# A change to a kernel

A Trainium2 kernel in raw Bass. Each change is traced through the code before it is run; then its result is given, and at the end why.

## The inputs

From the reference program:

~~~python
D_MODEL = 1024
BATCH = 1
SEQ = 1024
DEPTH = 1
DEC_BATCH = 1
DEC_SEQ = 64
PAST_LEN = 256
CHUNK = 64
Q_BLOCK = 128
N_HEADS = 8
HEAD_DIM = 64
ATTN_WIDTH = N_HEADS * HEAD_DIM
N_IDX_HEADS = 8
IDX_DIM = 64
TOPK_MAX = 256
GMLP_GROUPS = 4
GMLP_GROUP_DIM = 128
GMLP_WIDTH = GMLP_GROUPS * GMLP_GROUP_DIM
GMLP_CHUNK = 128
MIX_WIDTH = ATTN_WIDTH + GMLP_WIDTH
IN_SIZES = (ATTN_WIDTH, ATTN_WIDTH, ATTN_WIDTH, N_IDX_HEADS * IDX_DIM, IDX_DIM, N_IDX_HEADS, GMLP_WIDTH, GMLP_WIDTH)
IN_WIDTH = sum(IN_SIZES)
N_MEM = 256
MEM_HEADS = 4
MEM_HEAD_DIM = 128
MEM_WIDTH = MEM_HEADS * MEM_HEAD_DIM
D_FF = 4 * D_MODEL
EPS = 1e-6
LN_EPS = 1e-5
kernel_name = "hybrid_dsa_gmlp_stream_step"
_drawn_inputs = setup_inputs
def setup_inputs(seed: int = 0) -> dict:
    key = jax.random.key(seed)
    ks = jax.random.split(key, 32)
    f32 = jnp.float32
    nrm = lambda k, shape, scale: (jax.random.normal(k, shape, f32) * scale)
    gain = lambda k, shape: 1.0 + 0.01 * jax.random.normal(k, shape, f32)
    return {
        "x_prompt": nrm(ks[0], (BATCH, SEQ, D_MODEL), 1.0),
        "x_sample": nrm(ks[1], (DEC_BATCH, DEC_SEQ, D_MODEL), 1.0),
        "cache_attn_k": nrm(ks[2], (DEPTH, DEC_BATCH, PAST_LEN, N_HEADS, HEAD_DIM), 1.0),
        "cache_attn_v": nrm(ks[3], (DEPTH, DEC_BATCH, PAST_LEN, N_HEADS, HEAD_DIM), 1.0),
        "cache_idx_k": nrm(ks[4], (DEPTH, DEC_BATCH, PAST_LEN, IDX_DIM), 1.0),
        "cache_mem_k": nrm(ks[5], (DEPTH, DEC_BATCH, N_MEM, MEM_HEADS, MEM_HEAD_DIM), 1.0),
        "cache_mem_v": nrm(ks[6], (DEPTH, DEC_BATCH, N_MEM, MEM_HEADS, MEM_HEAD_DIM), 1.0),
        "mem_prompt": nrm(ks[7], (BATCH, N_MEM, D_MODEL), 1.0),
        "g_mix_pre": gain(ks[8], (DEPTH, D_MODEL)),
        "w_in": nrm(ks[9], (DEPTH, D_MODEL, IN_WIDTH), D_MODEL ** -0.5),
        "ln_gmlp_g": gain(ks[10], (DEPTH, GMLP_WIDTH)),
        "ln_gmlp_b": nrm(ks[11], (DEPTH, GMLP_WIDTH), 0.02),
        "w_s": nrm(ks[12], (DEPTH, GMLP_GROUPS, GMLP_CHUNK, GMLP_CHUNK), GMLP_CHUNK ** -0.5),
        "b_s": nrm(ks[13], (DEPTH, GMLP_GROUPS, GMLP_CHUNK), 0.1),
        "w_o": nrm(ks[14], (DEPTH, MIX_WIDTH, D_MODEL), MIX_WIDTH ** -0.5),
        "g_mix_post": gain(ks[15], (DEPTH, D_MODEL)),
        "g_mem_kv": gain(ks[16], (DEPTH, D_MODEL)),
        "w_mk": nrm(ks[17], (DEPTH, D_MODEL, MEM_WIDTH), D_MODEL ** -0.5),
        "w_mv": nrm(ks[18], (DEPTH, D_MODEL, MEM_WIDTH), D_MODEL ** -0.5),
        "g_mem_pre": gain(ks[19], (DEPTH, D_MODEL)),
        "w_mq": nrm(ks[20], (DEPTH, D_MODEL, MEM_WIDTH), D_MODEL ** -0.5),
        "w_mo": nrm(ks[21], (DEPTH, MEM_WIDTH, D_MODEL), MEM_WIDTH ** -0.5),
        "g_mem_post": gain(ks[22], (DEPTH, D_MODEL)),
        "g_ffn_pre": gain(ks[23], (DEPTH, D_MODEL)),
        "w1": nrm(ks[24], (DEPTH, D_MODEL, D_FF), D_MODEL ** -0.5),
        "w2": nrm(ks[25], (DEPTH, D_FF, D_MODEL), D_FF ** -0.5),
        "g_ffn_post": gain(ks[26], (DEPTH, D_MODEL)),
    }
def setup_inputs(seed=0):
    import zlib
    import numpy as np
    out = dict(_drawn_inputs(seed))
    spreads = {}
    factors = {'ln_gmlp_g': 5.442,
     'ln_gmlp_b': 2.755,
     'g_mix_post': 7.839,
     'g_mem_kv': 5.705,
     'g_mem_pre': 8.0,
     'g_mem_post': 8.0,
     'g_ffn_pre': 8.0,
     'g_ffn_post': 8.0}
    for name, (base, spread) in spreads.items():
        noise = np.random.default_rng([zlib.crc32(name.encode()), seed]).standard_normal(out[name].shape)
        drawn = base * np.exp(spread * noise) if base else spread * noise
        out[name] = jnp.asarray(drawn.astype(out[name].dtype))
    for name, factor in factors.items():
        out[name] = (out[name] * factor).astype(out[name].dtype)
    return out
~~~

## The kernel

This version passes the check below. Parts that the changes do not touch are left out, as marked.

~~~python
import concourse.bass as bass
from concourse import mybir
from contextlib import ExitStack
F32 = mybir.dt.float32
F32R = mybir.dt.float32r
BF16 = mybir.dt.bfloat16
I32 = mybir.dt.int32
ALU = mybir.AluOpType
ACT = mybir.ActivationFunctionType
AX = mybir.AxisListType
P = 128
D = 1024
KD = D // P
SEQ, DEC, PAST = 1024, 64, 256
T = SEQ + DEC
NP = SEQ // P
NT = NP + 1
# ... lines 18 to 34 left out
LIM = [P * (i + 1) for i in range(NP)] + [SKEYS]
# ... lines 36 to 38 left out
STACKS_BEHIND = 4 * ((NP + 3) * P + (MCOLS - SKEYS) + 3 * DEC)
# ... lines 40 to 43 left out
def rows_of(t):
    return DEC if t == NP else P
# ... lines 46 to 50 left out
    def put(self, name, shape, dtype=F32):
# ... lines 52 to 99 left out
    def wait(self, pe, n, off=0):
# ... lines 101 to 106 left out
def gemm_features(c, pe, slot, bank, width=P, w=None, blocks=range(len(TB))):
    w = w or c.w
    for k in range(KD):
        for n, (part, x) in enumerate(((w.hi, c.hth), (w.hi, c.htl), (w.lo, c.hth))):
            for b in blocks:
                o, size = TB[b]
                last = pe.matmul(c.ps[0:width, bank + b, 0:size], part[:, slot, k * width:(k + 1) * width],
# ... lines 114 to 133 left out
def norm_inputs(c, m):
# ... lines 135 to 151 left out
    def src(t):
        if t < NP:
            return c.x_prompt[0, tok(t), :]
        return c.x_sample[0, :, :] if t == NP else c.mem_prompt[0, (t - NT) * P:(t - NT + 1) * P, :]
# ... lines 156 to 245 left out
def index_scores(c, m):
# ... lines 247 to 265 left out
    with nc.Block() as block:
        @block.sync
        def _(sync):
# ... lines 269 to 272 left out
            sync.dma_start(c.o_ikp[0, 0].rearrange("(t p) e -> p t e", p=P), ikn[:, 0:NP, 0:HD]).then_inc(stores, 16)
            sync.dma_start(c.o_iks[0, 0], ikn[0:DEC, NP, 0:HD]).then_inc(stores, 16)
# ... lines 275 to 339 left out
        def _(dve):
# ... lines 341 to 353 left out
            dve.tensor_scalar(iws[:, 0:NP, :], ikn[:, 0:NP, HD:IKW], scale, None, ALU.mult).then_inc(iws_done, 1)
            dve.tensor_scalar(iws[0:DEC, NP, :], ikn[0:DEC, NP, HD:IKW], scale, None, ALU.mult).then_inc(iws_done, 1)
# ... lines 356 to 369 left out
        def _(pe):
# ... lines 371 to 382 left out
            def mkv_matmul(u, i):
                out, mt, k, part = u // 2, u % 2, i // 3, i % 3
# ... lines 385 to 389 left out
                x, w = ((c.mth, c.w.hi), (c.mtl, c.w.hi), (c.mth, c.w.lo))[part]
# ... lines 391 to 400 left out
            for t in range(NT):
                r = rows_of(t)
                col = t * P if t < NP else SEQ + PAST
# ... lines 404 to 408 left out
            for u, (i, h) in enumerate(units):
# ... lines 410 to 412 left out
                k0 = 0 if i < NP else SEQ
# ... lines 414 to 465 left out
def project_select(c, m, scratch, stacks):
# ... lines 467 to 472 left out
    INITS = NP + NP - (NS - 1)
# ... lines 474 to 498 left out
    def store_to(kind, t):
# ... lines 500 to 502 left out
        return (o[0][0, 0, tok(t)] if t < NP else o[1][0, 0]).rearrange("t h d -> t (h d)")
    with nc.Block() as block:
        @block.sync
        def _(sync):
# ... lines 507 to 511 left out
            for n in range(AHEAD, NW):
# ... lines 513 to 522 left out
                for e in store_range:
                    kind, t = nat[e]
                    if kind == "z" and t < NP:
# ... lines 526 to 563 left out
        def _(act):
# ... lines 565 to 589 left out
            for e, (kind, t) in enumerate(nat):
# ... lines 591 to 593 left out
                if (kind, t) == ("v", NP):
# ... lines 595 to 613 left out
        def _(pe):
# ... lines 615 to 641 left out
            for e, (kind, t) in enumerate(nat):
# ... lines 643 to 645 left out
                if kind == "k":
                    if t == 0:
                        pe.wait_ge(feat_done, evac[8])
                    col = t * P if t < NP else SEQ + PAST
# ... lines 650 to 660 left out
                if (kind, t) == ("v", NP):
# ... lines 662 to 672 left out
        def _(dve):
# ... lines 674 to 678 left out
            for i in reversed(range(NP)):
# ... lines 680 to 686 left out
                    dve.memset(late, MASKED).then_inc(init_done, 1)
                inits += 1
            for t, v in ((cand, 0), (bits[:, 0:1], -1), (bits[:, 1:2], 1 << 30), (count, 0.0), (want, float(TOPK_P))):
                dve.memset(t[:] if t in (cand, count, want) else t, v).then_inc(init_done, 1)
                inits += 1
            dve.wait_ge(init_done, inits)
            dve.memset(want[:, NS - 1:NS], float(TOPK_S)).then_inc(init_done, 1)
            dve.wait_ge(init_done, inits + 1)
            def count_reaching(i, op, high_half=False, out=junk):
                for j in range(NS):
                    if j >= 2:
                        dve.wait_ge(counted, NS * i + (j - 1))
                    sc = score(j)
                    if high_half:
                        o = MOFF[SEL[j]] - MOFF[SEL[0]]
                        sc = high[0:rows_of(SEL[j]), o:o + LIM[SEL[j]]]
                    dve.tensor_scalar(out[0:sc.shape[0], j % 2, 0:sc.shape[1]], sc, col(cand, j).bitcast(F32), None, op, ALU.add,
                                      accum_out=col(count, j)).then_inc(counted, 1)
                dve.wait_ge(counted, NS * i + NS)
            def next_candidate(i):
                dve.tensor_tensor(short[:], count[:], want[:], ALU.is_lt).then_inc(short_done, 1)
                dve.wait_ge(short_done, i + 1)
                dve.tensor_scalar(toggle[:], short[:], bits[:, 0:1], None, ALU.mult).then_inc(toggle_done, 1)
                dve.wait_ge(toggle_done, i + 1)
                dve.scalar_tensor_tensor(out=cand[:], in0=toggle[:], scalar=bits[:, 1:2], in1=cand[:],
                                         op0=ALU.bitwise_xor, op1=ALU.bitwise_xor).then_inc(cand_done, 1)
                dve.wait_ge(cand_done, i + 1)
            count_reaching(0, ALU.is_ge, out=high_junk)
            next_candidate(0)
            dve.memset(bits[:, 0:1], 1 << 30).then_inc(bits_done, 1)
            dve.memset(bits[:, 1:2], 1 << 29).then_inc(bits_done, 1)
            dve.wait_ge(bits_done, 2)
            dve.wait_ge(high_done, NS)
            for first, end in ((1, HIGH), (HIGH, 32)):
                with dve.Fori(first, end) as i:
                    count_reaching(i, ALU.is_ge, end == HIGH, high_junk if end == HIGH else junk)
                    next_candidate(i)
                    dve.tensor_scalar(bits[:], bits[:], 1, None, ALU.logical_shift_right).then_inc(bits_done, 1)
                    dve.wait_ge(bits_done, i + 2)
                if end == HIGH:
                    dve.sem_inc(high_used, 1)
            count_reaching(32, ALU.is_gt)
            dve.tensor_tensor(need[:], want[:], count[:], ALU.subtract).then_inc(sel_step, 1)
            dve.wait_ge(sel_step, 1)
            steps = 1
            for j in range(NS):
                sc = score(j)
                r, n = sc.shape
                thr = col(cand, j).bitcast(F32)
                def step(ins):
                    ins.then_inc(sel_step, 1)
                    dve.wait_ge(sel_step, steps + 1)
                    return steps + 1
                steps = step(dve.tensor_scalar(same[0:r, 0:n], sc, thr, None, ALU.is_equal))
                steps = step(dve.tensor_tensor_scan(rank[0:r, 0:n], same[0:r, 0:n], same[0:r, 0:n], 0.0, ALU.add, ALU.max))
                steps = step(dve.scalar_tensor_tensor(out=same[0:r, 0:n], in0=rank[0:r, 0:n], scalar=col(need, j), in1=same[0:r, 0:n],
                                                      op0=ALU.is_le, op1=ALU.mult))
                steps = step(dve.scalar_tensor_tensor(out=rank[0:r, 0:n], in0=sc, scalar=thr, in1=same[0:r, 0:n],
                                                      op0=ALU.is_gt, op1=ALU.add))
                steps = step(dve.tensor_scalar(sc, rank[0:r, 0:n], -MASKED, MASKED, ALU.mult, ALU.add))
            dve.wait_ge(ln_in, 48)
            for t in range(NT):
                r = rows_of(t)
                dve.wait_ge(mixed, t + 1)
                s = ps[:, t % 4, :].rearrange("p (g i) -> p g i", g=NG)[:, :, 0:r]
                dve.tensor_tensor(s, s, bsb[:, :, 0:r], ALU.add).then_inc(biased, 1)
                dve.wait_ge(biased, t + 1)
                u = c.cat[:, NG:2 * NG, tok(t)]
                dve.tensor_tensor(u, s, u, ALU.mult).then_inc(gated, 1)
                if t == NT - 2:
                    stacks.hi.wait(dve, 0, 3)
                    for n in range(3):
                        stacks.make_lo(dve, 0, 0, n)
    c.w.end(NW)
def attend_heads(c, m, stacks):
    nc, ps, sem = c.nc, c.ps, c.sem
    pts_out, gate = sem("h_pts_out"), stacks.gate
    kh, kl, qs, stack_hi, stack_lo = stacks.kh, stacks.kl, stacks.qs, stacks.hi, stacks.lo
    vs = m.put("h_v", [P, NP + 3, P])
    pt = m.put("h_pt", [P, MCOLS - SKEYS])
    pts = m.put("h_pts", [P, 3, DEC])
    assert m.at == stacks.at
    m.at = stacks.end
    LAG, BUFS = 2, 3
    sm = m.put("h_s", [P, BUFS, SEQ])
    mx, nm, su, rc = (m.put("h_" + n, [P, 4]) for n in ("mx", "nm", "su", "rc"))
    U = 2 * NT
    groups = [[list(range(a, min(a + 4, i + 1))) for a in range(0, i + 1, 4)] for i in range(NP)] + [[[0, 1, 2]]]
    uses = [sum(len(g) for g in groups[:i]) for i in range(NT + 1)]
    PER = uses[NT]
    OUTS, LEAVES = NP // 2 + 1, 3
    qk_done, masked, nm_done, exp_done, rc_done, scaled = (Loop(sem("h_" + n), U) for n in ("qk_done", "masked", "nm_done", "exp_done", "rc_done", "scaled"))
    tr_done, tr_out = (Loop(sem("h_" + n), 2 * PER) for n in ("tr_done", "tr_out"))
    pv_done = Loop(sem("h_pv_done"), 2 * OUTS)
    pv_out = Loop(sem("h_pv_out"), 2 * LEAVES)
    v_in = Loop(sem("h_v_in"), 48)
    wo_in, wo_hi, wo_lo = Loop(sem("h_wo_in"), 16), Loop(sem("h_wo_hi"), 1), Loop(sem("h_wo_lo"), 1)
    loops = [qk_done, masked, nm_done, exp_done, rc_done, scaled, tr_done, tr_out, pv_done, pv_out, v_in, wo_in, wo_hi, wo_lo]
    def turn(u):
        return u // NT * PER + uses[u % NT]
    def every_pair(eng, pair):
        pair(0, FIRST)
        with eng.Fori(1, NG) as p:
            pair(p, MIDDLE)
        pair(NG, REST)
    FIRST, MIDDLE, REST = range(3)
    def due(part, u):
        return u < 0 if part == REST else u < U and (u >= 0 or part == MIDDLE)
    def iterations(part):
        return range(LAG + 2 if part == REST else U)
    def outputs_due(part, u, after):
        return [(hh, i) for hh in (-1, 0, 1) for i in (1, 3, 5, 7, NP) if u == NT * hh + i + after + (1 if i == 1 else 0) and due(part, NT * hh + i)]
    def sample_out(hh):
        return ps[0:HD, 2 * ((hh * NT + NP) % 2) + 1, 0:DEC]
    with nc.Block() as block:
        @block.sync
        def _(sync):
            for s in loops:
                sync.sem_inc(s.sem, s.base)
            with sync.Fori(0, NG) as p:
                pv_done.wait(sync, p, 0)
                cols = bass.ds(p * P, P)
                sync.dma_start(vs[:, 0:NP, :], c.o_vp[0, 0].rearrange("(t p) h d -> p t (h d)", p=P)[:, :, cols]).then_inc(v_in.sem, 16)
                sync.dma_start(vs[:, NP:NP + 2, :], c.cache_attn_v[0, 0].rearrange("(t p) h d -> p t (h d)", p=P)[:, :, cols]).then_inc(v_in.sem, 16)
                sync.dma_start(vs[0:DEC, NP + 2, :], c.o_vs[0, 0].rearrange("t h d -> t (h d)")[:, cols]).then_inc(v_in.sem, 16)
                wo_lo.wait(sync, p, 0)
                sync.dma_start(c.w.raw[:, 1, :], c.w_o[0, bass.ds(p * P, P), :]).then_inc(wo_in.sem, 16)
        @block.scalar
        def _(act):
            def leave(p, u):
                hh, i = u // NT, u % NT
                pv_done.wait(act, p, OUTS * (hh - 1) + i // 2 + 1)
                for n, blocks in enumerate(groups[i]):
                    q = turn(u) + n
                    b = 4 + q % 2
                    tr_done.wait(act, p, q + 1)
                    k = len(blocks)
                    if i < NP:
                        act.activation(pt[:, MOFF[i] + blocks[0] * P:MOFF[i] + (blocks[0] + k) * P], ps[:, b, 0:k * P], ACT.Copy).then_inc(tr_out.sem, 1)
                    else:
                        act.activation(pts[:, 0:2, :], ps[:, b, 0:2 * DEC].rearrange("p (k q) -> p k q", k=2), ACT.Copy).then_inc(pts_out, 1)
                        act.activation(pts[0:DEC, 2, :], ps[0:DEC, b, 2 * DEC:3 * DEC], ACT.Copy).then_inc(tr_out.sem, 1)
            def outputs(p, hh, x):
                h = 64 * (hh % 2)
                cat = c.cat[h:h + 64, bass.ds(p if hh >= 0 else p - 1, 1), :].rearrange("a b n -> a (b n)")
                pv_done.wait(act, p, OUTS * hh + (2 * x + 2 if x < 2 else OUTS))
                if x < 2:
                    act.activation(cat[:, 512 * x:512 * x + 512], ps[0:HD, 6 + x, :], ACT.Copy).then_inc(pv_out.sem, 1)
                else:
                    act.activation(cat[:, SEQ:T], sample_out(hh), ACT.Copy).then_inc(pv_out.sem, 1)
            def pair(p, part):
                for u in iterations(part):
                    if 1 <= u <= 3 and part != REST:
                        if u == 1:
                            qk_done.wait(act, p, 0)
                            act.sem_inc(gate, 1)
                        stacks.make_hi(p, 1, u - 1, lambda out, x: act.activation(out, x, ACT.Copy))
                    if due(part, u - LAG):
                        leave(p, u - LAG)
                    for hh, i in outputs_due(part, u, LAG + 2):
                        if i in (3, 7, NP):
                            outputs(p, hh, (3, 7, NP).index(i))
                    if part != REST:
                        i = u % NT
                        r = rows_of(i)
                        s = sm[0:r, u % BUFS, 0:LIM[i]]
                        nm_done.wait(act, p, u + 1)
                        act.activation(s, s, ACT.Exp, scale=HD ** -0.5, bias=nm[0:r, u % BUFS:u % BUFS + 1],
                                       accum_out=su[0:r, u % BUFS:u % BUFS + 1]).then_inc(exp_done.sem, 1)
            every_pair(act, pair)
        @block.gpsimd
        def _(pool):
            def split(p):
                tile = bass.ds(p, 1)
                raw = c.w.raw[:, 1:2, :]
                wo_in.wait(pool, p, 16)
                stack_lo.wait(pool, p, 6)
                pool.sem_inc(gate, 1)
                pool.tensor_copy(c.w.hi[:, tile, :], raw).then_inc(wo_hi.sem, 1)
                wo_hi.wait(pool, p, 1)
                pool.sem_inc(gate, 1)
                pool.tensor_tensor(c.w.lo[:, tile, :], raw, c.w.hi[:, tile, :].bitcast(F32), ALU.subtract).then_inc(wo_lo.sem, 1)
                wo_lo.wait(pool, p, 1)
            with pool.Fori(1, NG) as p:
                stacks.make_los(pool, p - 1, 1)
                split(p - 1)
                qk_done.wait(pool, p, NT - U)
                stacks.make_his(pool, p, 0)
                stacks.make_los(pool, p, 0)
            stacks.make_los(pool, NG - 1, 1)
            split(NG - 1)
        @block.vector
        def _(dve):
            def pair(p, part):
                for u in range(1) if part == REST else range(U):
                    if part != REST:
                        i = u % NT
                        r, n = rows_of(i), len(halves(LIM[i]))
                        j = u % BUFS
                        s = sm[0:r, j, 0:LIM[i]]
                        qk_done.wait(dve, p, u + 1)
                        tr_done.wait(dve, p, turn(u - BUFS) + len(groups[(u - BUFS) % NT]))
# ... lines 889 to 894 left out
                    if due(part, u - 1):
                        v = u - 1
                        i, j = v % NT, v % BUFS
# ... lines 898 to 905 left out
        def _(pe):
            def transposes(p, u):
# ... lines 908 to 910 left out
                for n, blocks in enumerate(groups[i]):
                    q = turn(u) + n
                    tr_out.wait(pe, p, q - 1)
                    if i == NP:
                        pe.sem_inc(gate, 1)
                    for x, j in enumerate(blocks):
                        k = min(P, LIM[i] - j * P)
                        last = pe.transpose(ps[0:k, 4 + q % 2, x * r:(x + 1) * r], sm[0:r, u % BUFS, j * P:j * P + k], c.ident[0:r, 0:r])
                    last.then_inc(tr_done.sem, 1)
            def output(p, u):
# ... lines 921 to 923 left out
                if i == NP:
                    for j in range(3):
                        k = P if j < 2 else DEC
                        last = pe.matmul(sample_out(hh), vs[0:k, NP + j, h], pts[0:k, j, :], start=(j == 0), stop=(j == 2))
# ... lines 928 to 940 left out
            def pair(p, part):
                for u in iterations(part):
                    if part != REST:
# ... lines 944 to 951 left out
                        k0 = 0 if i < NP else SEQ
# ... lines 953 to 957 left out
                    for hh, i in outputs_due(part, u, LAG + 1):
                        output(p, NT * hh + i)
                    if due(part, u - LAG):
                        transposes(p, u - LAG)
# ... lines 962 to 1087 left out
def mix_output(c, m, ahead):
# ... lines 1089 to 1095 left out
    e = Epilogue(c, m, "oe", lambda t: ps[0:rows_of(t), 2 * (t % 2):2 * (t % 2) + 2, :],
                 lambda t: c.x_prompt[0, tok(t), :] if t < NP else c.x_sample[0], lambda t: c.x1[tok(t), :],
# ... lines 1098 to 1168 left out
def memory_attend(c, m, w, rooms):
# ... lines 1170 to 1186 left out
    with nc.Block() as block:
# ... lines 1188 to 1281 left out
        def _(pe):
# ... lines 1283 to 1298 left out
            for u in range(len(units) + 3):
                if u < len(units):
                    t, hp = units[u]
                    r, s = rows_of(t), int(t == NP)
# ... lines 1303 to 1318 left out
                if u >= 3:
                    v = u - 3
                    t, hp = units[v]
                    r, s = rows_of(t), int(t == NP)
# ... lines 1323 to 1350 left out
def feed_forward(c, m):
# ... lines 1352 to 1361 left out
    e = Epilogue(c, m, "fe", lambda t: y[0:rows_of(t), t, :].rearrange("p (b n) -> p b n", b=2),
                 lambda t: c.x2[tok(t), :], lambda t: c.o_y[0, tok(t), :] if t < NP else c.o_ys[0], c.g_ffn_post, None, None, late)
# ... lines 1364 to 1513 left out
def hybrid_stream_step(nc, ins, outs, phases=99, debug=None):
    with ExitStack() as stack:
# ... lines 1516 to 1568 left out
        if phases >= 7:
            a = Memory(nc, slots.at)
            rooms = [Memory(nc, ring_at + 4 * W * (2 + 4 * part + 2)) for part in range(2)]
# ... lines 1572 to 1589 left out
    for name, shape in _OUTS:
# ... lines 1591 to 1594 left out
~~~

## The check

Each version is built for the chip and then run in the instruction-level simulator with its race detector on. The run must end, and the outputs must be finite and agree with the reference within bounds. A version can fail by a data race, a semaphore race, a deadlock, NaN or inf, wrong values, a read of memory that it has not written, or a refusal by the build. The simulator fills memory that was never written with NaN and refuses most reads of bytes that still belong to an earlier tile.

## Change 1, to the kernel above

~~~diff
--- before.py
+++ after.py
@@ -767,7 +767,7 @@
     pts = m.put("h_pts", [P, 3, DEC])
     assert m.at == stacks.at
     m.at = stacks.end
-    LAG, BUFS = 2, 3
+    LAG, BUFS = 3, 4
     sm = m.put("h_s", [P, BUFS, SEQ])
     mx, nm, su, rc = (m.put("h_" + n, [P, 4]) for n in ("mx", "nm", "su", "rc"))
     U = 2 * NT
~~~

### Trace

1. The diff has one hunk, in `attend_heads`. `LAG` goes from 2 to 3 and `BUFS` from 3 to 4. `sm` goes from [P,3,1024] to [P,4,1024]. The slot indices `u % BUFS` of `sm`, `mx`, `nm`, `su`, `rc` change, as do the `tr_done` wait on `u - BUFS`, `iterations(REST)`, and the iterations in which `leave`, `transposes`, `output` and `outputs` run.

2. Space: `sm` grows by 1024*4 = 4096 bytes per partition. The value of `stacks.end` and the body of `put` are left out, so the total cannot be formed. The statistics tiles are `[P, 4]`, so column 3 exists and slot 3 stays in bounds.

3. Does the tail still drain? `iterations(REST)` is `range(5)`. Transposes cover u-3 = -3..-1 for u=0..2. `output` for i=NP, hh=-1 falls at -1+4 = 3, and the ACT `outputs` at -1+5 = 4. All lie inside 0..4. i=7 gives 2 and 3; i=5 gives 0. For i=3, hh=1, `output` runs at 16 and `outputs` at 17, both before U=18. Nothing is dropped.

4. Is there a wait cycle? DVE unit u waits for the transposes of u-4, which PE issues in iteration u-1; before the change it was u-3, also in iteration u-1. Transposes of v wait at most for the last group of v-1, which `leave(v-1)` moves in ACT iteration v+2, one earlier than PE's v+3. No cycle appears in the printed lines.

5. Sample output bank: for unit 8, `sample_out` gives bank 1. It is written in PE iteration 12 and read in ACT iteration 13. If scores alternate bank pairs by unit, the next two-half score on that pair is unit 14 (i=5). The PE waits that guard it lie in left-out lines, so this stays open; the order of issue still fits.

6. Slots within one pair: p=0, u=0..3 use slots 0,1,2,3; u=4 uses slot 0 after the transposes of unit 0; u=17 uses 17%4 = 1. Transposes of 14 in iteration 17 read slot 2, and 14%4 = 2. Inside a pair the producer and consumer agree.

7. Slots across pairs: u restarts at 0 while lagging work uses negative u. Does `u % BUFS` name the same slot for -1 and 17? This needs U = 2*9 = 18 to be a multiple of BUFS. With 3, 18%3 = 0: -1%3 = 2 and 17%3 = 2. With 4, 18%4 = 2:
   - unit 15 is written in slot 3 and read back as -3 in slot 1;
   - unit 16 is written in slot 0 and read back as -2 in slot 2;
   - unit 17 is written in slot 1 and read back as -1 in slot 3.
   
   `every_pair` calls `pair(p, MIDDLE)` and `pair(NG, REST)`, where `due` admits these negative units, so the mismatch is met at every pair boundary.

8. What orders the first such read? At p=1, u=0 PE runs `transposes(1, -3)` and reads `sm[0:r, u % BUFS, ...]`, slot 1. The last writers of slot 1 are DVE's masked scores of unit 17 and ACT's in-place `act.activation(s, s, ACT.Exp, ...)` for unit 17. The natural guard of this transpose is `scaled` for unit 15, which DVE gives in its iteration 16 (`v = u - 1`), before it handles unit 17. The exact line is among those left out, but its count is by unit and not by slot.

9. Could another PE wait cover Exp of unit 17? `output(p, -4)` in iteration 0 needs the probabilities of unit 14; `leave(14)` stands in ACT iteration 17 before `Exp` of 17, so it does not. `tr_out.wait(pe, p, q - 1)` reaches at most the preceding unit 14, with the same result. The score matmul of unit 0 would need the bank pair of unit 16. None of the increments seen follows ACT's Exp of 17. PE's read of slot 1 is therefore unordered with that write, and with DVE's writes of unit 17. The Trainium skill's architecture overview says that engines run in parallel and synchronise only through semaphores.

10. Values: DVE at p=1, u=0 has v=-1, so j=3. It would normalise slot 3, unit 15's rows, a second time, while unit 17's slot 1 is never normalised. Transposes of -3 take unit 17's data for unit 15's keys. The context of query tiles 6, 7 and of the sample for the second head of each pair would be wrong even with lucky timing. All these bytes were written earlier, so no unwritten read arises.

11. Weighing: the drain and the wait counts hold. The failing fact is 18 not divisible by 4, so lagging work across the pair boundary uses slots that its semaphores do not guard. The unordered slot 1 access comes at the first boundary, before any output comparison. Wrong values rank second, and a space refusal from 4 KiB more remains possible but unseen. The forecast is a data race on `sm` between PE's transpose and the Exp or mask write of unit 17.

Verdict before the run: it fails with a data race (chance of passing: 3 in 100).

### Result

The version failed with a data race.

~~~text
RaceCondition: Single-core race (core 0)
WRITE(h_s_3891) without proper synchronization with prior op WRITE(h_s_3891) which is DVE instruction #619, but this WRITE is only synchronized with DVE instructions through #618.
Prior Instruction I-4691 : DVE TensorScalarPtr wait:S[h_rc_done]>=49 out=[dt.float32@h_s_3891_set:[[4096, 128], [1, 1024]]] in=[dt.float32@h_s_3891_set:[[4096, 128], [1, 1024]], dt.float32@h_rc_3895_set:[[4, 128], [1, 1]]] op0=AluOpType.mult reverse0=False op1=AluOpType.bypass reverse1=False apply_transpose=False is_tensor_scalar_addr=False is_scalar_tensor_tensor=False is_tensor_tensor_scan=False negate_second_output=False  update:S[h_scaled]++1
Current Instruction I-4708 : DVE TENSOR_TENSOR_REDUCE_ADD_MAX out=[dt.float32@h_s_3891_set:[[4096, 128], [1, 128]], dt.float32@h_mx_3892_set:[[4, 128], [1, 1]]] in=[dt.float32@ps_set:[[4096, 128], [1, 128]], dt.float32@mask_52_set:[[4928, 128], [1, 128]], -300000000000000000000000000000000000000, 1] isa_opcode=174 verify=True op_name=TENSOR_TENSOR_REDUCE_ADD_MAX rd1_en=True subdim=0 shape=CustomDveShape.TTSS imm2=0.0 row=1 perf_max=0 stateful=False 
~~~

## Trying a fix

Step 7 found it: slots lose their period at the pair boundary. The prior 1024-column scaling by `h_rc` fits unit 16, the current 128-column write unit 0, both slot 0; DVE #619 is the prior write, #618 the last one covered, since unit 0 waits only for unit -4.

~~~diff
--- before.py
+++ after.py
@@ -771,4 +771,8 @@
     sm = m.put("h_s", [P, BUFS, SEQ])
     mx, nm, su, rc = (m.put("h_" + n, [P, 4]) for n in ("mx", "nm", "su", "rc"))
+    def buffer_of(u):
+        return u % U % (BUFS if u % U < U - 2 * LAG else LAG)
+    def reuse_distance(u):
+        return LAG if buffer_of(u) == buffer_of(u - LAG) else BUFS
     U = 2 * NT
     groups = [[list(range(a, min(a + 4, i + 1))) for a in range(0, i + 1, 4)] for i in range(NP)] + [[[0, 1, 2]]]
@@ -850,8 +854,9 @@
                         i = u % NT
                         r = rows_of(i)
-                        s = sm[0:r, u % BUFS, 0:LIM[i]]
+                        j = buffer_of(u)
+                        s = sm[0:r, j, 0:LIM[i]]
                         nm_done.wait(act, p, u + 1)
-                        act.activation(s, s, ACT.Exp, scale=HD ** -0.5, bias=nm[0:r, u % BUFS:u % BUFS + 1],
-                                       accum_out=su[0:r, u % BUFS:u % BUFS + 1]).then_inc(exp_done.sem, 1)
+                        act.activation(s, s, ACT.Exp, scale=HD ** -0.5, bias=nm[0:r, j:j + 1],
+                                       accum_out=su[0:r, j:j + 1]).then_inc(exp_done.sem, 1)
             every_pair(act, pair)
         @block.gpsimd
@@ -883,8 +888,9 @@
                         i = u % NT
                         r, n = rows_of(i), len(halves(LIM[i]))
-                        j = u % BUFS
+                        j = buffer_of(u)
                         s = sm[0:r, j, 0:LIM[i]]
                         qk_done.wait(dve, p, u + 1)
-                        tr_done.wait(dve, p, turn(u - BUFS) + len(groups[(u - BUFS) % NT]))
+                        before = u - reuse_distance(u)
+                        tr_done.wait(dve, p, turn(before) + len(groups[before % NT]))
                         dve.sem_inc(gate, 1)
                         dve.tensor_tensor_reduce(out=s.rearrange("p (b n) -> p b n", b=n), in0=ps[0:r, 2 * (u % 2):2 * (u % 2) + n, 0:LIM[i] // n],
@@ -895,5 +901,5 @@
                     if due(part, u - 1):
                         v = u - 1
-                        i, j = v % NT, v % BUFS
+                        i, j = v % NT, buffer_of(v)
                         r = rows_of(i)
                         exp_done.wait(dve, p, v + 1)
@@ -916,5 +922,5 @@
                     for x, j in enumerate(blocks):
                         k = min(P, LIM[i] - j * P)
-                        last = pe.transpose(ps[0:k, 4 + q % 2, x * r:(x + 1) * r], sm[0:r, u % BUFS, j * P:j * P + k], c.ident[0:r, 0:r])
+                        last = pe.transpose(ps[0:k, 4 + q % 2, x * r:(x + 1) * r], sm[0:r, buffer_of(u), j * P:j * P + k], c.ident[0:r, 0:r])
                     last.then_inc(tr_done.sem, 1)
             def output(p, u):
~~~

Units 0 to 11 cycle over four slots and 12 to 17 over three, so -3, -2, -1 name the slots of 15, 16, 17. Units 0, 1, 2 now wait for those transposes, which PE issues in iterations 0, 1, 2 after scores that DVE has already released. The build held the larger `sm`. The main risk is a left-out wait on output banks that assumes `LAG` 2. Chance of passing: 80 in 100.

The patched version passed the check.

The run confirms that a slot mapping with period U, used by masking, Exp, scaling and transposes, together with the reuse wait from `reuse_distance`, removes the fault with `LAG` 3 and `BUFS` 4 kept; it was not run on a chip. The mapping alone would not do: unit 0 would share slot 0 with unit 15 and still wait only for unit 14. It gives up part of the four-deep buffering: units 15 to 17 and 0 to 2 wait for the unit three back, and none of units 12 to 17 uses slot 3. Unit 3 waits for unit -1 although slot 3 last held -7, more order than needed. The forecast's "DVE has already released" and its bank risk rest on left-out lines.

## Why change 1 failed

The rule comes from the code: where u restarts in each pair and lagging work uses negative u, `u % BUFS` names one slot only if U is a multiple of `BUFS`. Before the change 18 % 3 = 0, and `u - BUFS` = -3 named unit 15, the last in slot 0. A chip would be harmed whatever the timing: transposes of -3, -2, -1 read slots 1, 2, 3, while their data lie in 3, 0, 1.

The trace in hindsight. The forecast was right, and step 7 decided it; its three slot pairs recount correctly. Step 11's "between PE's transpose and the Exp or mask write of unit 17" is not the reported pair: the message names two DVE writes. The trace never tested DVE's own reuse wait across the boundary, so step 11's "the drain and the wait counts hold" is false for that wait: for unit 0 it counts unit -4, which is unit 14, while slot 0 last held unit 16. Its PE pair was not reported and rests on left-out waits (steps 8 and 9).

Step 10's "normalise slot 3, unit 15's rows, a second time" overstates: i = NP has 64 rows, so the other 64 stay untouched. Its "All these bytes were written earlier" does not hold for writes to `sm`. In the first pair slot 1 holds units 1, 5, 9, 13 and 17, none wider than 768 columns, while the transposes of -3 (i = 6) read 896. Slot 2 is written to at most 896 columns, while those of -2 (i = 7) read 1024. The wrong values were never reached by a run.

Step 2's space doubt is settled: the version was built and simulated. On step 5's bank doubt, the patched version keeps `LAG` 3 and the check reported nothing there.

To carry over. When a ring's depth changes and its index restarts in each outer iteration while lagging work uses negative indices, check that lagging work names the slot that its data were written to. With a plain modulo by the depth this needs an inner count that is a multiple of the depth; otherwise a mapping with the period of the inner count serves, as in the patch. Then check that the reuse wait at the boundary covers the last unit in the slot, as well as the reads.
